# A change to a kernel

A Trainium2 kernel in raw Bass. Each change is traced through the code before it is run; then its result is given, and at the end why.

## The inputs

From the reference program:

~~~python
D_MODEL = 2048
BATCH = 1
SEQ = 256
DEPTH = 1
N_HEADS_ATTN = 8
HEAD_DIM = 128
N_IDX_HEADS = 16
IDX_DIM = 64
TOPK_MAX = 256
Q_BLOCK = 128
N_RET_HEADS = 8
RET_QK_DIM = 128
RET_V_DIM = 256
RET_CHUNK = 128
N_MEM = 256
N_MEM_HEADS = 4
MEM_HEAD_DIM = 256
D_FF = -(-8 * D_MODEL // (3 * 256)) * 256
ROPE_THETA = 10000.0
EPS = 1e-6
N_BRANCHES = 3
A_WIDTH = N_HEADS_ATTN * HEAD_DIM
IDX_Q_WIDTH = N_IDX_HEADS * IDX_DIM
RET_QK_WIDTH = N_RET_HEADS * RET_QK_DIM
RET_V_WIDTH = N_RET_HEADS * RET_V_DIM
MEM_WIDTH = N_MEM_HEADS * MEM_HEAD_DIM
COL_SIZES = (A_WIDTH, A_WIDTH, A_WIDTH, IDX_Q_WIDTH, IDX_DIM, N_IDX_HEADS,
             RET_QK_WIDTH, RET_QK_WIDTH, RET_V_WIDTH, RET_V_WIDTH, MEM_WIDTH, N_BRANCHES * D_MODEL)
COL_SPLITS = tuple(sum(COL_SIZES[:i + 1]) for i in range(len(COL_SIZES) - 1))
IN_COLS = sum(COL_SIZES)
DEPTH_2 = 2
N_A = DEPTH_2 // 2
N_B = DEPTH_2 - N_A
SSM_WIDTH = D_MODEL
SSM_GROUP = 16
SSM_GROUPS = SSM_WIDTH // SSM_GROUP
N_KV = 4
def setup_inputs(seed=0):
    out = dict(first_inputs(seed))
    for name, value in second_inputs(seed + 1).items():
        if name != "x":
            out[name + "_2"] = value
    return out
def setup_inputs(seed=0):
    import zlib
    import numpy as np
    out = dict(_drawn_inputs(seed))
    spreads = {}
    factors = {'g_mem': 6.442,
     'norm_g_2': 8.0,
     'mod_b_2': 8.0,
     'ssm_lam_re_2': 64.0,
     'ssm_lam_im_2': 3.712,
     'ssm_log_step_2': 4.01,
     'ssm_b_re_2': 5.117,
     'ssm_b_im_2': 4.981,
     'ssm_c_re_2': 5.218,
     'ssm_c_im_2': 5.082,
     'ssm_w_glu_2': 3.71,
     'ssm_b_glu_2': 8.0,
     'kv_norm_g_2': 8.0,
     'kv_mod_b_2': 8.0,
     'cmp_pe_2': 8.0,
     'cmp_w1_2': 2.725,
     'cmp_b1_2': 34.723,
     'cmp_b2_2': 64.0,
     'final_norm_g_2': 8.162}
    for name, (base, spread) in spreads.items():
        noise = np.random.default_rng([zlib.crc32(name.encode()), seed]).standard_normal(out[name].shape)
        drawn = base * np.exp(spread * noise) if base else spread * noise
        out[name] = __import__('jax').numpy.asarray(drawn.astype(out[name].dtype))
    for name, factor in factors.items():
        out[name] = (out[name] * factor).astype(out[name].dtype)
    return out
~~~

## The kernel

This version passes the check below. Parts that the changes do not touch are left out, as marked.

~~~python
from contextlib import ExitStack
import concourse.bass as bass
import numpy as np
from concourse import mybir
F32 = mybir.dt.float32
F32R = mybir.dt.float32r
I32 = mybir.dt.int32
ALU = mybir.AluOpType
ACT = mybir.ActivationFunctionType
AX = mybir.AxisListType.X
P = 128
S = 256
D = 2048
TT = S // P
KT = D // P
# ... lines 16 to 18 left out
N_ATT, N_IDX, N_RET, N_MEM = 8, 16, 8, 4
TOPK = min(256, S // 4)
FF_T = 5632 // P
NQ, NKV, HPG, HD = 16, 4, 4, 128
CMP_STRIDE, CMP_LEN = 16, 32
N_CMP = (S - CMP_LEN) // CMP_STRIDE + 1
# ... lines 25 to 29 left out
RING, UNIT = 4, 2048
HALF = UNIT // 2
LEAD = 2
CHUNK = 512
KG = 4
FF_PARTS = (24, FF_T - 24)
PIECES = ["s5_scale", "s5_shift", "s5_gate", "kv_shift", "kv_scale", "nsa_shift", "nsa_scale", "nsa_gate"]
# ... lines 37 to 47 left out
def with_mods(units, pieces):
    out, per = [], -(-len(units) // len(pieces))
    for n, piece in enumerate(pieces):
        part, done = units[n * per:(n + 1) * per], 0
        for j, unit in enumerate(part):
            want = min(KT, (j + 1) * KT // (len(part) - 4))
            out += [unit] + [("mod", piece, k) for k in range(done, want)]
            done = want
    return out
PLAN, B0, NB = [], {}, {}
# ... lines 58 to 74 left out
    B0[_name], NB[_name] = BANKS, _banks
# ... lines 76 to 119 left out
EARLY, CST = 2560, 898 + len(VECS) * KT
ARENA = 48, 64
O_ADDS = NKV * TT + 2 * NQ
def heads_in_turn(name, n, first=0):
    out = []
    for h in range(n + 2):
        out += [(name + "_logits", first + h)] * (h < n)
        out += [(name + "_turn", first + h - 1)] * (1 <= h <= n)
        out += [(name + "_values", first + h - 2)] * (h >= 2)
    return out
DUE_TURNS = []
ROPED = ("iq", "rq", "rk", "aq", "ak")
def spread(phase, tasks=()):
    out, done = [], 0
    units = segment(phase)
    n = sum(x[0] == "unit" for x in units)
    for step in units:
        out += [step]
        if step[0] == "unit":
            want = -(-len(tasks) * (step[2] + 1) // n)
            out += tasks[done:want]
            done = want
            for due in DUE_TURNS:
                due[0] -= 1
            while DUE_TURNS and DUE_TURNS[0][0] == 0:
                out += [DUE_TURNS.pop(0)[1]]
        elif step[2] == KT - 1:
            DUE_TURNS.append([2, ("mod_sum", step[1])])
            DUE_TURNS.append([3, ("mod_turn", step[1])])
    return out
def with_ropes(steps):
    out, due = [], []
    for s in steps:
        out += [s]
        if s[0] == "unit":
            out += [x for wait, x in due if wait == 0]
            due = [(wait - 1, x) for wait, x in due if wait]
            if s[1] == "ik":
                due += [(0, ("rope", "ik", 0))]
# ... lines 159 to 162 left out
def two_heads(steps):
    out = []
    for step in steps:
        out += [("idx", step[1]), ("idx", step[1] + 1)] if step[0] == "idx_pair" else [step]
    return out
# ... lines 168 to 182 stand in the diff
    return [("turn_" + kind, j) for j in js]
def between(steps, extra):
    out = []
    for step in steps:
        out += [step] + (extra.get(step[2], []) if step[0] == "unit" else [])
    return out
def nsa_steps():
    s = [("norm", "x3", j) for j in range(KT // 2)] + spread("kvt")
    s += [("cmp_hidden", 0), ("cmp_hidden", 1)]
    s += spread("kvn", [("hn", 0), ("hn", 1), ("cmp_out", 0), ("hn", 2), ("hn", 3), ("cmp_out", 1)])
    s += spread("nq", [("few_cut", "ngate"), ("ngate", 0), ("ngate_back", 0)])
# ... lines 194 to 196 left out
    for c in range(3 * NKV):
        g, br = divmod(c, 3)
        u = 4 * c + 1
        if br == 0:
# ... lines 201 to 204 left out
            continue
# ... lines 206 to 212 left out
    for step in spread("nz"):
# ... lines 214 to 238 left out
SIDE = {}
# ... lines 240 to 273 left out
class Steps:
    def __init__(self, eng, sem):
        self.eng, self.sem, self.n, self.i, self.stride = eng, sem, 0, None, 0
# ... lines 277 to 279 left out
    def wait(self):
        self.eng.wait_ge(self.sem, self.n if self.i is None else self.i * self.stride + self.n)
# ... lines 282 to 286 left out
def program(nc, A, out, x_kept):
    with ExitStack() as ctx:
        def sb(name, shape):
            return ctx.enter_context(nc.sbuf_tensor(name, shape, F32))
        def sem(name):
            return ctx.enter_context(nc.semaphore(name))
# ... lines 293 to 298 left out
        def r32(ap):
            return bass.AP(tensor=fast[ap.tensor.name][:].tensor, offset=ap.offset, ap=ap.ap)
        def as32(ap):
            return r32(ap).bitcast(F32)
        ring = two_types("ring", [P, RING, UNIT])
        hi = two_types("hi", [P, RING, UNIT])
        arena = [two_types("arena_low", [P, ARENA[0] * 256]), two_types("arena_high", [P, ARENA[1] * 256])]
        work = sb("work", [P, 7, CHUNK])
        early = sb("early", [P, EARLY])
        perms = early[:, 0:2 * P].rearrange("p (k m) -> p k m", k=2)
        w_iw = early[:, 256:512].rearrange("p (k n) -> p k n", k=KT)
        ropes = early[:, 512:1536].rearrange("p (k t) -> p k t", k=4)
        selbias = early[:, 1536:2048].rearrange("p (t s) -> p t s", t=TT)
        ikT = early[:, 2048:2560].rearrange("p (h s) -> p h s", h=2)
        w_ng = early[:, 0:768].rearrange("p (k n) -> p k n", k=KT)
# ... lines 314 to 343 left out
        def area(kb, n):
            piece, at = (0, kb) if kb < ARENA[0] else (1, kb - ARENA[0])
            return arena[piece][:, at * 256:at * 256 + n]
# ... lines 347 to 350 left out
        def pair(kb_hi, kb_lo, n=KT):
            return feats(kb_hi, n), feats(kb_lo, n)
        hT, memT, mem_in, x_in = pair(0, 16), pair(32, 48), tokens(64), tokens(80)
        mkT, mv, mqT, o_cT = feats(64, 8), tokens(72, 1024), feats(80, 8), pair(96, 104, 8)
        iqT, score, top = feats(32, 8), tokens(40, S), tokens(42, S)
        rqT, rkT, rv = feats(48, 8), feats(56, 8), tokens(64)
# ... lines 357 to 395 left out
        hkvT, hnT, cin = pair(0, 16), pair(64, 48), area(64, 4 * NKV * S).rearrange(
# ... lines 397 to 407 left out
        prob, probT = (0, 1), (2, 3)
        TMP = (4, 5, 6)
# ... lines 410 to 424 left out
        def stream_bank(b):
            return psum[:, b % 4, :]
        def side_bank(n):
            return psum[:, 4 + n % 4, :]
        landed = [sem(f"ring_half{s}_landed") for s in range(2 * RING)]
        units_done, first_tile_done = sem("units_done"), sem("first_tile_done")
        hi_made = sem("hi_made")
        cut_done = sem("cut_done")
        rounded = sem("rounded")
        evacuated = [sem(f"stream_bank{b}_evacuated") for b in range(4)]
        side_done = sem("side_done")
        side_read = [sem(f"side_bank{b}_read") for b in range(4)]
        consts_landed, x_landed = sem("consts_landed"), sem("x_landed")
        mem_landed = [sem(f"mem_tile{t}_landed") for t in range(TT)]
        decay_landed, rows_landed = sem("decay_landed"), sem("rows_landed")
        norm_squares, norm_mean, norm_root, norm_scaled = (sem("norm_" + n) for n in ("squares", "mean", "root", "scaled"))
        roped, idx_added = sem("roped"), sem("idx_added")
        head_max, head_exp, head_prob = sem("head_max"), sem("head_exp"), sem("head_prob")
        ret_var, ret_root, ret_gated = sem("ret_var"), sem("ret_root"), sem("ret_gated")
        res_mean, res_root, res_added = sem("res_mean"), sem("res_root"), sem("res_added")
        act_ready, trig_done, s5_ready = sem("c_act_ready"), sem("trig_done"), sem("s5_ready")
        act_steps, dve_steps, pool_steps = sem("act_steps"), sem("dve_steps"), sem("pool_steps")
        ang_ready, rope_ready = sem("ang_ready"), sem("rope_ready")
        mod_gain, gate_kept, gate_landed = sem("mod_gain"), sem("gate_kept"), sem("gate_landed")
        ssm_landed = [sem(f"ssm_in{b}_landed") for b in range(3)]
        ssm_prepared, ssm_u_ready = (sem("ssm_" + n) for n in ("prep", "u"))
        a_kept, raw_landed, raw_kept = sem("ssm_a_kept"), sem("ssm_raw_landed"), sem("ssm_raw_kept")
        mask_made = sem("ssm_mask_made")
        ssm_turns, ssm_frac, ssm_trig, ssm_fall = (sem("ssm_" + n) for n in ("turns", "frac", "trig", "fall"))
        ssm_in_done, ssm_prod, ssm_back, ssm_direct, ssm_y = (
            sem("ssm_" + n) for n in ("in", "prod", "back", "direct", "y"))
        cmp_vblock, v_zero, o_added = sem("cmp_vblock"), sem("v_zero"), sem("o_added")
        out_ready, out_stored = sem("out_ready"), sem("out_stored")
        late_landed, y_hi, y_cut, hn_hi, hn_cut = (sem(n) for n in ("late_landed", "y_hi", "y_cut", "hn_hi", "hn_cut"))
        s5_raw_landed, x_again_landed, final_row_landed = sem("s5_raw_landed"), sem("x_again_landed"), sem("final_row_landed")
# ... lines 460 to 470 stand in the diff
            return side_read[n % 4], n // 4 + 1
        def multiplied(phase, u):
            return units_done, 2 * POS[("unit", phase, u)] + 2
        def visited(step):
# ... lines 475 to 477 left out
        def emptied(b):
            of, count = EMPTIED[b]
            return evacuated[of], count
        def sides(phase, pair):
            b = (B0[phase] + 2 * pair) % 4
# ... lines 483 to 485 left out
        def ffn_place(phase, u):
            c = u // 8
            group = c + (phase == "ff1") * FF_GROUPS[0]
            return group, B0[phase] + 4 * c, work[:, 2 * (group % 2):2 * (group % 2) + 2, :]
        def act_tiles(x, j):
            return both(x, j - (j >= 2 * FF_GROUPS[0]) * 2 * FF_GROUPS[0])
        def last_banks(phase):
            return [emptied(B0[phase] + NB[phase] - 1 - i) for i in range(min(4, NB[phase]))]
        def last_reads(uses):
            return [read(n) for n in uses[-4:]]
# ... lines 496 to 510 left out
        def _(sp):
# ... lines 512 to 533 left out
            for turn in range(TURNS_FROM, TURNS_TO):
                for s in range(2 * RING):
                    sp.wait_ge(units_done, turn * (2 * RING) + (s + 1 - 2 * RING))
                    sp.wait_ge(cut_done, turn * (2 * RING) + (s + 1 - 2 * RING))
                    src = stored(turn * RING + s // 2, s % 2)
# ... lines 539 to 549 left out
        def _(pe):
# ... lines 551 to 706 left out
            def turn_low(n, a, ready):
                bank = free_side(n)
                pe.wait_ge(*ready)
                for at, frm in enumerate((0, 1, 2)):
                    mm = pe.transpose(bank[:, at * P:(at + 1) * P], work[:, prob[a % 2], frm * P:(frm + 1) * P], ident[:, :])
# ... lines 712 to 720 left out
            def side(step):
                kind, n = step[0], SIDE[step]
                if kind == "norm":
                    tag, j = step[1:]
                    if j % 2 == 0:
                        pe.wait_ge(norm_scaled, 4 * (TT * NORMS[tag] + 1) + j // 2 + 1)
                    turn_tokens({"mem": mem_in, "x": x_in}.get(tag, xn), j, n)
                elif kind == "mod_sum":
# ... lines 729 to 748 stand in the diff
                elif kind == "idx":
                    h = step[1]
                    if h % 2:
# ... lines 752 to 757 stand in the diff
                            rows = slice(64 * r, 64 * r + 64)
                            mm = pe.matmul(rows_of(bank, t), iqT[rows, h // 2, t * P:(t + 1) * P],
                                           ikT[rows, r, 0:(t + 1) * P], start=True, stop=True)
                            if t == 1:
# ... lines 762 to 773 left out
                elif kind == "att_logits":
                    if step[1] == 0:
                        pe.wait_ge(roped, ROPE[("rope", "ak", 3)] + 1)
# ... lines 777 to 784 left out
                elif kind == "mem_values":
# ... lines 786 to 788 left out
                    pe.wait_ge(*read(SIDE[("mem_turn", h)]))
# ... lines 790 to 998 left out
        def _(act):
# ... lines 1000 to 1042 left out
            def local(step):
                if step[0] == "hn":
                    part = slice(4 * step[1], 4 * step[1] + 4)
                    act.activation(r32(hnT[0][:, part, :]), hnT[1][:, part, :], ACT.Copy).then_inc(hn_hi, 1)
# ... lines 1047 to 1051 left out
                elif step[0] == "angles":
                    for which in range(2):
                        act.wait_ge(ang_ready, which + 1)
                        did(act.activation(ropes[:, 2 * which + 1, :], rope_ang[which], ACT.Sin,
                                           scale=turn_sign[:, which:which + 1]))
                        did(act.activation(rope_abs, rope_ang[which], ACT.Abs))
                        did.wait()
                        act.activation(ropes[:, 2 * which, :], rope_abs, ACT.Sin, scale=-1.0,
                                       bias=half_pi[:, 0:1]).then_inc(rope_ready, 1)
# ... lines 1061 to 1071 stand in the diff
                    if step[1] == 0:
                        act.activation(s5_dt, s5_raw[:, 2, :], ACT.Exp).then_inc(s5_ready, 1)
                    if step[1] != 2:
                        return
                    act.wait_ge(s5_ready, 2)
                    did(act.activation(s5_sin, s5_thr, ACT.Sin))
                    act.activation(s5_sin2, s5_thr, ACT.Sin, scale=0.5).then_inc(trig_done, 1)
            def exps(a, src, dst, scale):
                at = 16 + 8 * (a % 2)
                did(act.activation(dst[0], src[0], ACT.Exp, bias=stat[:, at + 2:at + 3], scale=scale,
                                   accum_out=stat[:, at + 4:at + 5]))
                return act.activation(dst[1], src[1], ACT.Exp, bias=stat[:, at + 3:at + 4], scale=scale,
                                      accum_out=stat[:, at + 5:at + 6])
            def copy_bank(phase, b, dst, func=ACT.Copy):
                act.activation(dst, stream_bank(B0[phase] + b), func).then_inc(evacuated[(B0[phase] + b) % 4], 1)
            T_DST = {"mk": mkT, "mq": mqT, "su": uT, "sz": zT[1], "nq": qT}
            N_DST = {"mv": mv, "av": av, "rv": rv}
            def cut(g, i=None, per=0):
                if g >= UNITS or PLAN[g][0] == "mod" or PLAN[g][1] == "cw":
                    return
                for h in range(2):
                    value = 16 * (g // RING + 1)
                    act.wait_ge(landed[(2 * g + h) % (2 * RING)], value if i is None else i * (per // RING * 16) + value)
# ... lines 1095 to 1100 stand in the diff
                n = (phase == "fo1") * 4 * TT + TT * c + t
                if n:
                    act.wait_ge(res_squares, n)
                at = 32 + 4 * t + c
                act.activation(work[:, TMP[0], :], y[:, t, c * CHUNK:(c + 1) * CHUNK], ACT.Square,
                               accum_out=stat[:, at:at + 1]).then_inc(res_squares, 1)
            def wo_square(c, t):
                b = B0["wo"] + 2 * c + t
                if c or t:
                    act.wait_ge(res_squares, TT * c + t)
                act.activation(work[:, TMP[0], :], stream_bank(b), ACT.Square,
                               accum_out=stat[:, 32 + 4 * t + c:33 + 4 * t + c]).then_inc(res_squares, 1)
            def last_of_wo(t):
                act.wait_ge(*((first_tile_done, ENDS["wo"]) if t == 0 else multiplied("wo", 15)))
                wo_square(3, t)
            def last_of_fo1(t):
                act.wait_ge(*emptied(B0["fo1"] + 6 + t))
                square("fo1", 3, t)
            def keep_gate(n):
                piece = PIECES.index(("s5_gate", "nsa_gate")[n])
                act.wait_ge(*read(SIDE[("mod_turn", piece)]))
# ... lines 1122 to 1125 left out
                act.dma_start((row, nsa_row)[n], x_kept[n:n + 1, :].broadcast_to([P, D])).then_inc(gate_landed, 16)
            def wide_copy(phase, pair, dst):
                act.wait_ge(*multiplied(phase, 2 * pair + 1))
                act.activation(two(dst), sides(phase, pair)[1], ACT.Copy).then_inc(wide_copied, 1)
            def swap(phase, pair):
# ... lines 1131 to 1136 stand in the diff
                    ins = act.activation(work[at:at + half, TMP[2], :], work[other:other + half, TMP[r % 2], :], ACT.Copy)
                    if at + half < P:
                        did(ins)
                ins.then_inc(rope_swapped, 1)
            def unit(phase, u):
                if phase in ROPED and u % 2:
                    r = ROPE[("rope", phase, u // 2)]
                    if r >= 2:
                        act.wait_ge(roped, r - 1)
                    wide_copy(phase, u // 2, work[:, TMP[r % 2], :])
                elif phase in ("mq", "nq") and u % 2:
                    wide_copy(phase, u // 2, both(T_DST[phase], u // 2))
                elif phase == "kvt" and u % 2 and u < 8:
                    if u >= 4:
                        act.wait_ge(cin_made, u // 2 - 1)
                    wide_copy(phase, u // 2, work[:, TMP[u // 2 % 2], :])
                elif phase == "kvt" and u % 2:
                    wide_copy(phase, u // 2, both(ksT if u < 12 else kwT, (u // 2) % 2))
                elif phase in T_DST and u % 2:
                    act.wait_ge(*multiplied(phase, u))
                    copy_bank(phase, u // 2, both(T_DST[phase], u // 2), ACT.Silu if phase == "sz" else ACT.Copy)
# ... lines 1158 to 1170 stand in the diff
                    for t in range(TT):
                        copy_bank(phase, 2 * c + t, N_DST[phase][:, t, c * CHUNK:(c + 1) * CHUNK])
                elif phase == "rg" and u % 4 == 3:
                    act.wait_ge(*multiplied(phase, u))
# ... lines 1175 to 1177 left out
                    for t in range(TT):
                        copy_bank(phase, 2 * c + t, work[:, TMP[t], :], ACT.Silu)
                elif phase == "wo" and u % 4 == 3 and u < 15:
                    c = u // 4
                    act.wait_ge(*multiplied(phase, u))
                    for t in range(TT):
                        wo_square(c, t)
                elif phase == "mix" and u % MIX_HALF + 1 in MIX_GATES:
                    m = 6 * (u // MIX_HALF) + MIX_GATES.index(u % MIX_HALF + 1)
                    b = B0["mix"] + 4 * m
                    act.wait_ge(*multiplied(phase, u))
                    for t in range(TT):
                        act.wait_ge(*emptied(b + t + 2 - 8))
                        act.activation(work[:, (m % 2) * 2 + t, :], stream_bank(b + t),
                                       ACT.Sigmoid).then_inc(evacuated[(b + t) % 4], 1)
                elif phase in ("ff0", "ff1") and u % 8 == 3:
                    group, b, made = ffn_place(phase, u)
                    act.wait_ge(*multiplied(phase, u))
                    if group >= 2:
                        act.wait_ge(*written(SIDE[turns_of(group - 2)[1]]))
                    for t in range(TT):
                        copy_bank(phase, b - B0[phase] + t, made[:, t, :], ACT.Silu)
                elif phase == "fo0" and (u + 1) % (FF_PARTS[0] // KG) == 0:
                    act.wait_ge(*multiplied(phase, u))
# ... lines 1202 to 1204 left out
                elif phase == "fo1" and (u + 1) % (FF_PARTS[1] // KG) == 0 and u + 1 < FF_PARTS[1]:
                    c = u // (FF_PARTS[1] // KG)
                    for t in range(TT):
                        act.wait_ge(*emptied(B0[phase] + 2 * c + t))
                        square(phase, c, t)
                elif phase == "glu" and u % 2:
                    act.wait_ge(*multiplied(phase, u))
                    b = u // 2
                    for c in range(2):
                        ins = act.activation(work[:, b % 4, c * S:(c + 1) * S], stream_bank(B0["glu"] + b)[:, c * S:(c + 1) * S],
# ... lines 1215 to 1236 left out
            def side(step):
                kind, n = step[0], SIDE[step]
                done = side_read[n % 4]
                if kind == "norm":
# ... lines 1241 to 1245 left out
                    for c in range(2):
                        k = 2 * j + c
                        part = side_bank(n)[:, c * S:(c + 1) * S]
                        ins = act.activation(r32(dst[0][:, k, :]), part, ACT.Identity, scale=gain[:, k:k + 1],
                                             bias=0.0 if shift is None else shift[:, k:k + 1])
                        if tag == "x3":
                            gain2, shift2 = gains[:, 2, k:k + 1], modv[:, PIECES.index("nsa_shift"), k:k + 1]
                            ins = act.activation(hnT[1][:, k, :], part, ACT.Identity, scale=gain2, bias=shift2)
# ... lines 1254 to 1280 left out
                elif kind.endswith("_turn") and kind != "mod_turn":
                    a = HEADS[(kind[:3] + "_logits", step[1])]
                    act.wait_ge(*written(n))
                    if a >= 2:
                        act.wait_ge(*written(SIDE[VALUES[a - 2]]))
                    width = {"cmp_turn": 2 * P, "mem_turn": 2 * S}.get(kind, LOW)
                    act.activation(work[:, probT[a % 2], 0:width], side_bank(n)[:, 0:width], ACT.Copy).then_inc(done, 1)
                elif kind == "turn_act":
                    act.wait_ge(*written(n))
                    act.activation(r32(act_tiles(actT[0], step[1])), side_bank(n), ACT.Copy).then_inc(rounded, 1)
                elif kind in ("mem_values", "att_values", "turn_y", "turn_mix", "turn_o"):
# ... lines 1292 to 1294 left out
                    if kind == "att_values":
                        act.activation(r32(dst[:, j, :]), side_bank(n)[:, 0:S], ACT.Copy).then_inc(rounded, 1)
                    else:
                        act.activation(r32(both(dst, j)), side_bank(n), ACT.Copy).then_inc(rounded, 1)
                    if kind == "mem_values" and j == N_MEM - 1:
# ... lines 1300 to 1303 left out
                elif kind == "mod_sum":
                    act.wait_ge(*written(n))
                    act.activation(sums_of(step[1])[:, 0:CHUNK], side_bank(n), ACT.Copy).then_inc(done, 1)
                elif kind == "s5_rows":
                    act.wait_ge(*written(n))
                    act.activation(aT, side_bank(n)[0:64, 0:2 * P], ACT.Copy).then_inc(done, 1)
                    act.wait_ge(*read(n))
                    act.dma_start(a_wide.rearrange("c (q r) n -> (c q) r n", r=32),
                                  aT.unsqueeze(1).broadcast_to([64, 32, 2 * P])).then_inc(a_kept, 16)
                elif kind == "cmp_hidden":
                    act.wait_ge(*written(n))
                    act.activation(hid[:, step[1], :], side_bank(n)[:, 0:NKV * N_CMP], ACT.Gelu_apprx_tanh).then_inc(done, 1)
# ... lines 1316 to 1325 stand in the diff
                                   ACT.Sigmoid).then_inc(done, 1)
            def steps(todo):
                for step in todo:
                    for x in visited(step):
                        cut(POS[x] + LEAD)
# ... lines 1331 to 1342 left out
            squares("mem", mem_in, tokens(0)[:, 0, :], mem_landed)
# ... lines 1344 to 1353 left out
            act.wait_ge(*written(SIDE[("mod_turn", MIX_PIECE + 1)]))
# ... lines 1355 to 1455 left out
        def _(dve):
            did = Steps(dve, dve_steps)
            def then(ins):
                did(ins)
                did.wait()
# ... lines 1461 to 1570 left out
            def maximum(a, src, scale):
                at = 16 + 8 * (a % 2)
                if scale == HD ** -0.5:
                    for t in range(TT):
                        did(dve.tensor_reduce(stat[:, at + t:at + t + 1], rows_of(src, t), AX, ALU.max))
                    did.wait()
# ... lines 1577 to 1579 left out
            def top_k(step):
                if step[0] == "topk":
                    t, part = step[1:]
                    if (t, part) == (0, 0):
                        dve.wait_ge(idx_added, N_IDX)
# ... lines 1585 to 1595 left out
            def rope(step):
                r = ROPE[step]
                phase, b = step[1:]
                w = 1 if phase in ("ik", "iq") else 0
                heads = 1 if phase == "ik" else 2
                raw, swapped = (work[:, TMP[k], 0:heads * S].rearrange("p (h t) -> p h t", h=heads) for k in (r % 2, 2))
                cos, sin = (ropes[:, 2 * w + k, :].unsqueeze(1).broadcast_to([P, heads, S]) for k in range(2))
                if r == 0:
                    dve.wait_ge(rope_ready, 2)
                if phase == "ik":
# ... lines 1606 to 1618 stand in the diff
            def local(step):
                if step[0] == "rms":
                    dve.wait_ge(x_landed, 16)
                    for t in range(TT):
                        rms("x", x_in, x_in, t)
# ... lines 1624 to 1628 left out
                    pass
                elif step[0] == "hn":
                    q = step[1]
                    dve.wait_ge(hn_hi, q + 1)
                    whole, top_part = (x[:, 4 * q:4 * q + 4, :] for x in (hnT[1], hnT[0]))
# ... lines 1634 to 1640 stand in the diff
                    next(states_parts)
                else:
                    top_k(step)
            def flat2(ap):
                return ap.rearrange("p (t s) -> p t s", t=TT)
            def side(step):
                kind, n = step[0], SIDE[step]
                done = side_read[n % 4]
                if kind == "norm":
# ... lines 1650 to 1652 left out
                    for c in range(2):
                        k = 2 * j + c
                        part, hi_k, lo_k = side_bank(n)[:, c * S:(c + 1) * S], dst[0][:, k, :], dst[1][:, k, :]
                        if shift is None:
                            ins = dve.scalar_tensor_tensor(out=r32(lo_k), in0=part, scalar=gain[:, k:k + 1], in1=as32(hi_k),
                                                           op0=ALU.mult, op1=ALU.subtract)
                        else:
                            did(dve.tensor_scalar(lo_k, part, gain[:, k:k + 1], shift[:, k:k + 1], ALU.mult, ALU.add))
                    if shift is not None:
                        did.wait()
                        ins = dve.tensor_tensor(r32(both(dst[1], j)), both(dst[1], j), as32(both(dst[0], j)), ALU.subtract)
                    ins.then_inc(done, 1)
                elif kind == "turn_act":
                    dve.wait_ge(rounded, ROUNDED[step] + 1)
                    top_part, low_part = (act_tiles(x, step[1]) for x in actT)
                    dve.tensor_tensor(r32(low_part), side_bank(n), as32(top_part), ALU.subtract).then_inc(done, 1)
                elif kind in ("mem_values", "att_values", "turn_y", "turn_mix", "turn_o"):
# ... lines 1670 to 1672 left out
                    if kind == "att_values":
                        dve.tensor_tensor(r32(dst[1][:, j, :]), side_bank(n)[:, 0:S], as32(dst[0][:, j, :]),
                                          ALU.subtract).then_inc(done, 1)
                    else:
                        dve.tensor_tensor(r32(both(dst[1], j)), side_bank(n), as32(both(dst[0], j)), ALU.subtract).then_inc(done, 1)
# ... lines 1678 to 1685 left out
                elif kind == "idx":
# ... lines 1687 to 1690 left out
                    for t in range(TT):
                        keys = score[:, t, 0:(t + 1) * P]
                        ins = dve.scalar_tensor_tensor(out=keys, in0=rows_of(work[:, prob[h % 2], :], t),
# ... lines 1694 to 1752 left out
                elif kind == "cmp_out" and step[1] == 1:
# ... lines 1754 to 1760 left out
                    for h in range(HPG):
                        ins = dve.tensor_copy(v_blocks[32 * h:32 * h + N_CMP, :, h * P:(h + 1) * P], v_tmp[0:N_CMP, :, :])
# ... lines 1763 to 1819 left out
            def unit(phase, u):
# ... lines 1821 to 1828 left out
                elif phase == "kvt" and u % 2 and u < 8:
# ... lines 1830 to 1834 left out
                    for half in range(2):
                        pe_ = cmp_pe[:, j, half * CMP_STRIDE:(half + 1) * CMP_STRIDE]
                        ins = dve.tensor_tensor(
# ... lines 1838 to 1854 left out
                elif phase == "mix" and u % MIX_HALF + 1 in MIX_ENDS:
# ... lines 1856 to 1859 left out
                    for t in range(TT):
# ... lines 1861 to 1865 left out
                        else:
                            dve.tensor_tensor(gate, stream_bank(b + t), gate, ALU.mult).then_inc(mix_part, 1)
                            dve.wait_ge(mix_part, c * 4 + (br - 1) * 2 + t + 1)
                            dve.wait_ge(*emptied(b - 4 + t))
                            dve.tensor_tensor(dst, dst, gate, ALU.add).then_inc(evacuated[(b + t) % 4], 1)
                elif phase in ("ff0", "ff1") and u % 8 == 7:
                    _, b, made = ffn_place(phase, u)
                    dve.wait_ge(*multiplied(phase, u))
                    for t in range(TT):
                        dve.wait_ge(*emptied(b + t))
                        dve.tensor_tensor(made[:, t, :], stream_bank(b + 2 + t), made[:, t, :],
                                          ALU.mult).then_inc(evacuated[(b + 2 + t) % 4], 1)
                elif phase == "wo" and u % 4 == 3 and u < 15:
                    dve.wait_ge(*multiplied(phase, u))
                    for t in range(TT):
                        times_gain(0, u // 4, t)
                elif phase == "glu" and u % 2:
                    b = u // 2
                    sig = work[:, b % 4, :]
# ... lines 1885 to 1888 left out
                    then(dve.tensor_scalar(r32(top_part), whole, 1.0, None, ALU.mult))
                    dve.tensor_tensor(r32(whole), whole, as32(top_part), ALU.subtract).then_inc(evacuated[(B0["glu"] + b) % 4], 1)
# ... lines 1891 to 1893 left out
            def cut(g, i=None, per=0, per_hi=0, halves_=(0, 1)):
                if g >= UNITS:
                    return
                if PLAN[g][1] == "cw":
                    dve.wait_ge(cut_done, 2 * g)
                    dve.nop().then_inc(cut_done, 2)
                    return
                for h in halves_:
                    cols = slice(h * HALF, (h + 1) * HALF)
                    slot = ring[:, g % RING, cols]
# ... lines 1904 to 1909 stand in the diff
                    sums = sums_of(piece)[:, cols]
                    value = 16 * (g // RING + 1)
                    dve.wait_ge(landed[(2 * g + h) % (2 * RING)], value if i is None else i * (per // RING * 16) + value)
                    if k == 0 and piece in SUMS_BEFORE:
                        dve.wait_ge(*written(SIDE[("mod_turn", SUMS_BEFORE[piece])]))
                    dve.wait_ge(cut_done, 2 * g if i is None else i * (2 * per) + 2 * g)
                    if k == 0:
                        ins = dve.tensor_scalar(sums, slot, c_act[:, k:k + 1], None, ALU.mult)
                    else:
                        ins = dve.scalar_tensor_tensor(out=sums, in0=slot, scalar=c_act[:, k:k + 1], in1=sums,
                                                       op0=ALU.mult, op1=ALU.add)
                    ins.then_inc(cut_done, 1)
            def mod_vec(piece, n):
                dve.wait_ge(*written(n))
                sums = side_bank(n).rearrange("p (k c r) -> p c k r", k=4, c=4)[:, :, :, 0]
# ... lines 1925 to 1937 left out
            def times_gain(n, c, t):
# ... lines 1939 to 1941 left out
                if n == 0:
                    b = B0["wo"] + 2 * c + t
                    dve.tensor_tensor(y[:, t, cols], stream_bank(b), row[:, cols], ALU.mult).then_inc(evacuated[b % 4], 1)
# ... lines 1945 to 2005 left out
            def modulation(row_, gain, scale, n):
                ins = dve.scalar_tensor_tensor(out=gains[:, row_, :], in0=modv[:, PIECES.index(scale), :], scalar=1.0,
# ... lines 2008 to 2029 left out
            def skip(cc):
                b = y_bank(cc)
                dve.wait_ge(ssm_y, cc + 1)
                ins = dve.scalar_tensor_tensor(out=by_parity(uT[:, cc, :]), in0=ssm_u[cc % 2],
# ... lines 2034 to 2058 left out
            def back_sums():
                for part in range(2):
                    x = back_q[0][:, :, part, :]
                    ins = dve.tensor_tensor(x, x, back_q[1][:, :, 1 - part, :], ALU.add)
# ... lines 2063 to 2168 left out
def kernel(**inputs):
# ... lines 2170 to 2174 left out
    cols, at = {}, 0
    for name, n in (("aq", 1024), ("ak", 1024), ("av", 1024), ("iq", 1024), ("ik", 64), ("iw", 16), ("rq", 1024),
                    ("rk", 1024), ("rv", 2048), ("rg", 2048), ("mq", 1024), ("ga", D), ("gb", D), ("gc", D)):
        cols[name] = w[:, at:at + n]
# ... lines 2179 to 2208 left out
    for g, (kind, name, u) in enumerate(ORDER):
# ... lines 2210 to 2235 left out
    w_iw = cols["iw"].reshape(KT, P, N_IDX).transpose(1, 0, 2).reshape(P, -1)
    w_ng = qg[:, NQ * HD:NQ * HD + 3 * NQ].reshape(KT, P, 3 * NQ).transpose(1, 0, 2).reshape(P, -1)
# ... lines 2238 to 2245 left out
    step = np.repeat(x["ssm_log_step_2"][0][:, None], 64, 1)
# ... lines 2247 to 2250 left out
    for part, name in enumerate(("ssm_b_re_2", "ssm_b_im_2")):
# ... lines 2252 to 2256 left out
    for part, name in enumerate(("ssm_c_re_2", "ssm_c_im_2")):
# ... lines 2258 to 2275 left out
~~~

## The check

Each version is built for the chip and then run in the instruction-level simulator with its race detector on. The run must end, and the outputs must be finite and agree with the reference within bounds. A version can fail by a data race, a semaphore race, a deadlock, NaN or inf, wrong values, a read of memory that it has not written, or a refusal by the build. The simulator fills memory that was never written with NaN and refuses most reads of bytes that still belong to an earlier tile.

## Change 1, to the kernel above

~~~diff
--- before.py
+++ after.py
@@ -168,15 +168,15 @@
 def mixer_steps():
     att = heads_in_turn("att", N_ATT)
     ret = [x for h in range(N_RET + 1) for x in [("ret_scores", h)] * (h < N_RET) + [("ret_values", h - 1)] * (h > 0)]
-    idx = [("idx_w", 0), ("idx_w_back", 0)] + [("idx_pair", h) for h in range(0, N_IDX, 2)]
+    idx = [("idx_w_back", 0)] + [("idx_pair", h) for h in range(0, N_IDX, 2)]
     topk = [("topk", t, r) for t in range(TT) for r in range(TOPK // 16)] + [("topk_end",)]
     s = [("norm", "mem", j) for j in range(KT // 2)] + spread("mk", [("rms", "x"), ("angles",)])
     x_norm = [("norm", "x", j) for j in range(KT // 2)]
     params = [("s5_params", part) for part in range(5)]
     s += spread("mv", x_norm[:2] + params[:1] + x_norm[2:4] + params[1:2] + x_norm[4:6] + params[2:3] + x_norm[6:] + params[3:])
     s += spread("mq")
-    r = (spread("ik") + spread("iq", heads_in_turn("mem", N_MEM) + [("few_cut", "idx_w")]))
-    r += two_heads(spread("rq", idx[:6])) + two_heads(spread("rk", idx[6:])) + spread("rv", topk)
+    r = (spread("ik") + spread("iq", heads_in_turn("mem", N_MEM)))
+    r += two_heads(spread("rq", idx[:5])) + two_heads(spread("rk", idx[5:])) + spread("rv", topk)
     r += spread("aq", ret[:6]) + spread("ak", ret[6:12]) + spread("av", ret[12:] + [("s5_params", 5), ("s5_rows",)])
     return s + with_ropes(r) + spread("rg", att)
 def turned(kind, *js):
@@ -460,11 +460,17 @@
         consts_made, res_squares = sem("consts_made"), sem("res_squares")
         few_hi, few_cut = sem("few_hi"), sem("few_cut")
         wide_copied, rope_swapped, cin_made = (sem(n) for n in ("wide_copied", "rope_swapped", "cin_made"))
+        ik_copied = sem("ik_copied")
         glu_gate, sel_ready, ssm_gelu = sem("glu_gate"), sem("sel_ready"), sem("ssm_gelu")
         pos_landed, s5_params, mix_part = sem("pos_landed"), sem("s5_params"), sem("mix_part")
         p_cmp = work[:, TMP[0], 0:2 * P]
-        few_w = {"idx_w": (w_iw, N_IDX, area(44, 512), area(46, 512)), "ngate": (w_ng, 3 * NQ, area(16, 1024), area(20, 1024))}
-        few = {"idx_w": work[:, probT[0], 0:S], "ngate": work[:, TMP[2], 0:S]}
+        few_w = {"ngate": (w_ng, 3 * NQ, area(16, 1024), area(20, 1024))}
+        few = {"idx_w": early[:, 0:S], "ngate": work[:, TMP[2], 0:S]}
+        def ik_parts(of, g, h):
+            cols = of[:, g % RING, h * HALF:(h + 1) * HALF].rearrange("p (k n) -> p k n", n=P)
+            return cols, cols[:, :, 64:64 + N_IDX]
+        def iw_half(h):
+            return w_iw[:, h * KT // 2:(h + 1) * KT // 2, :]
         def written(n):
             return side_done, n + 1
         def read(n):
@@ -729,20 +735,19 @@
                     mod_sum(step[1], n)
                 elif kind == "mod_turn":
                     mod_turn(step[1], n)
-                elif kind in ("idx_w", "ngate"):
-                    src = hT if kind == "idx_w" else hnT
+                elif kind == "ngate":
                     _, m, top_part, low_part = few_w[kind]
                     bank = free_side(n)
-                    pe.wait_ge(few_cut, 1 if kind == "idx_w" else 2)
+                    pe.wait_ge(few_cut, 1)
                     for k in range(KT):
                         for x, (w, part) in enumerate(((top_part, 0), (top_part, 1), (low_part, 0))):
-                            mm = pe.matmul(bank[:, 0:S], r32(w[:, k * m:k * m + P]), r32(src[part][:, k, :]),
+                            mm = pe.matmul(bank[:, 0:S], r32(w[:, k * m:k * m + P]), r32(hnT[part][:, k, :]),
                                            start=(k == 0 and x == 0), stop=(k == KT - 1 and x == 2))
                     mm.then_inc(side_done, 1)
                 elif kind in ("idx_w_back", "ngate_back"):
                     m = N_IDX if kind == "idx_w_back" else 3 * NQ
                     bank = free_side(n)
-                    pe.wait_ge(*read(SIDE[(kind[:5], 0)]))
+                    pe.wait_ge(*(emptied(B0["ik"]) if kind == "idx_w_back" else read(SIDE[("ngate", 0)])))
                     for t in range(TT):
                         mm = pe.transpose(bank[:, t * m:(t + 1) * m], few[kind[:5]][0:m, t * P:(t + 1) * P], ident[0:m, 0:m])
                     mm.then_inc(side_done, 1)
@@ -752,6 +757,7 @@
                         return
                     if h == 0:
                         pe.wait_ge(roped, ROPE[("rope", "iq", 3)] + 1)
+                        pe.wait_ge(ik_copied, 1)
                     banks = [free_side(n), free_side(n + 1)]
                     for t in range(TT):
                         for r, bank in enumerate(banks):
@@ -1061,11 +1067,8 @@
                         act.wait_ge(rope_ready, which + 1)
                 elif step[0] == "few_cut":
                     w, m, top_part, _ = few_w[step[1]]
-                    if step[1] == "ngate":
-                        act.wait_ge(late_landed, 16)
-                        act.wait_ge(*multiplied("kvn", 7))
-                    else:
-                        act.wait_ge(*multiplied("mv", 7))
+                    act.wait_ge(late_landed, 16)
+                    act.wait_ge(*multiplied("kvn", 7))
                     act.activation(r32(top_part[:, 0:KT * m]), w.rearrange("p k n -> p (k n)"), ACT.Copy).then_inc(few_hi, 1)
                 elif step[0] == "s5_params":
                     act.wait_ge(s5_raw_landed, 16)
@@ -1095,6 +1098,12 @@
                     if g >= RING:
                         value = 2 * (g - RING) + h + 1
                         act.wait_ge(units_done, value if i is None else i * (2 * per) + value)
+                    if PLAN[g][1] == "ik":
+                        own, other = ik_parts(hi, g, h)
+                        did(act.activation(r32(own), ik_parts(ring, g, h)[0], ACT.Copy))
+                        did.wait()
+                        act.activation(r32(other), iw_half(h), ACT.Copy).then_inc(hi_made, 1)
+                        continue
                     cols = slice(h * HALF, (h + 1) * HALF)
                     act.activation(r32(hi[:, g % RING, cols]), ring[:, g % RING, cols], ACT.Copy).then_inc(hi_made, 1)
             def square(phase, c, t):
@@ -1131,6 +1140,8 @@
                 r = ROPE[("rope", phase, pair)]
                 act.wait_ge(*emptied(B0[phase] + 2 * pair))
                 act.wait_ge(roped, r)
+                if (phase, pair) == ("iq", 0):
+                    act.activation(ikT[64:128, 1, :], ikT[0:64, 0, :], ACT.Copy).then_inc(ik_copied, 1)
                 half = 32 if phase == "iq" else 64
                 for at in range(0, P, half):
                     other = at + half if at // half % 2 == 0 else at - half
@@ -1158,13 +1169,11 @@
                 elif phase == "ik":
                     act.wait_ge(*multiplied(phase, u))
                     b = B0[phase]
-                    did(act.activation(work[:, TMP[0], 0:S], stream_bank(b)[:, 0:S], ACT.Copy))
-                    for at in range(0, P, 32):
-                        other = at + 32 if at // 32 % 2 == 0 else at - 32
-                        ins = act.activation(work[at:at + 32, TMP[2], 0:S], stream_bank(b)[other:other + 32, 0:S], ACT.Copy)
-                        if at + 32 < P:
-                            did(ins)
-                    ins.then_inc(evacuated[b % 4], 1)
+                    did(act.activation(few["idx_w"][0:N_IDX, :], stream_bank(b)[64:64 + N_IDX, 0:S], ACT.Copy))
+                    did(act.activation(work[0:64, TMP[0], 0:S], stream_bank(b)[0:64, 0:S], ACT.Copy))
+                    did(act.activation(work[0:32, TMP[2], 0:S], stream_bank(b)[32:64, 0:S], ACT.Copy))
+                    did.wait()
+                    act.activation(work[32:64, TMP[2], 0:S], stream_bank(b)[0:32, 0:S], ACT.Copy).then_inc(evacuated[b % 4], 1)
                 elif phase in N_DST and u % 4 == 3:
                     act.wait_ge(*multiplied(phase, u))
                     c = u // 4
@@ -1316,10 +1325,9 @@
                 elif kind == "cmp_out" and step[1] == 0:
                     act.wait_ge(*written(n))
                     act.activation(kcT, side_bank(n)[:, 0:NKV * N_CMP], ACT.Identity, bias=b2_col).then_inc(done, 1)
-                elif kind in ("idx_w", "ngate"):
+                elif kind == "ngate":
                     act.wait_ge(*written(n))
-                    m = N_IDX if kind == "idx_w" else 3 * NQ
-                    act.activation(few[kind][0:m, :], side_bank(n)[0:m, 0:S], ACT.Copy).then_inc(done, 1)
+                    act.activation(few[kind][0:3 * NQ, :], side_bank(n)[0:3 * NQ, 0:S], ACT.Copy).then_inc(done, 1)
                 elif kind == "ngate_back":
                     act.wait_ge(*written(n))
                     act.activation(gates.rearrange("p t n -> p (t n)"), side_bank(n)[:, 0:TT * 3 * NQ],
@@ -1606,13 +1614,13 @@
                     dve.wait_ge(*emptied(B0[phase]))
                 else:
                     dve.wait_ge(rope_swapped, r)
+                if phase == "ik":
+                    raw, swapped, cos, sin = raw[0:64], swapped[0:64], cos[0:64], sin[0:64]
                 did(dve.tensor_tensor(raw, raw, cos, ALU.mult))
                 did(dve.tensor_tensor(swapped, swapped, sin, ALU.mult))
                 did.wait()
                 if phase == "ik":
-                    did(dve.tensor_tensor(ikT[0:64, 0, :], raw[0:64, 0, :], swapped[0:64, 0, :], ALU.add))
-                    dve.tensor_tensor(ikT[64:128, 1, :], raw[64:128, 0, :], swapped[64:128, 0, :],
-                                      ALU.add).then_inc(roped, 1)
+                    dve.tensor_tensor(ikT[0:64, 0, :], raw[:, 0, :], swapped[:, 0, :], ALU.add).then_inc(roped, 1)
                 else:
                     dst = {"iq": iqT, "aq": aqT, "ak": akT, "rq": rqT, "rk": rkT}[phase]
                     dve.tensor_tensor(dst[:, 2 * b:2 * b + 2, :], raw, swapped, ALU.add).then_inc(roped, 1)
@@ -1634,7 +1642,7 @@
                     dve.tensor_tensor(r32(whole), whole, as32(top_part), ALU.subtract).then_inc(hn_cut, 1)
                 elif step[0] == "few_cut":
                     w, m, top_part, low_part = few_w[step[1]]
-                    dve.wait_ge(few_hi, 1 if step[1] == "idx_w" else 2)
+                    dve.wait_ge(few_hi, 1)
                     dve.tensor_tensor(r32(low_part[:, 0:KT * m]), w.rearrange("p k n -> p (k n)"),
                                       as32(top_part[:, 0:KT * m]), ALU.subtract).then_inc(few_cut, 1)
                 elif step[0] == "s5_params":
@@ -1904,6 +1912,11 @@
                     if PLAN[g][0] == "unit":
                         value = 2 * HI[g] - 1 + h
                         dve.wait_ge(hi_made, value if i is None else i * (2 * per_hi) + value)
+                        if PLAN[g][1] == "ik":
+                            (own, other), (own_hi, other_hi) = (ik_parts(x, g, h) for x in (ring, hi))
+                            then(dve.tensor_tensor(r32(own), own, as32(own_hi), ALU.subtract))
+                            dve.tensor_tensor(r32(other), iw_half(h), as32(other_hi), ALU.subtract).then_inc(cut_done, 1)
+                            continue
                         dve.tensor_tensor(r32(slot), slot, as32(hi[:, g % RING, cols]), ALU.subtract).then_inc(cut_done, 1)
                         continue
                     _, piece, k = PLAN[g]
~~~

### Trace

1. Hunks in order.
   - `mixer_steps`: `idx_w` and its `few_cut` leave. `idx` has 9 entries, split 5 and 4.
   - Names: `ik_copied` is new; `few["idx_w"]` moves to `early[:, 0:256]`; `ik_parts` and `iw_half` are new.
   - PE: the `idx_w` matmuls go, `few_cut` is awaited at 1, `idx_w_back` waits on `emptied(B0["ik"])`, and idx waits on `ik_copied`.
   - ACT `few_cut`: ngate only.
   - ACT `cut`: two writes into `hi` for ik.
   - `swap`: copies `ikT` from partitions 0:64 to 64:128.
   - ACT unit ik: three copies, a wait, then a fourth.
   - ACT side: the `idx_w` evacuation goes.
   - DVE rope: ik on 64 partitions. DVE `few_hi` is awaited at 1.
   - DVE `cut`: two subtractions for ik.

2. Shapes in `ik_parts`. HALF is 1024, so `"p (k n) -> p k n", n=P` gives k = 8, and `own` is [128, 8, 128]. `cols[:, :, 64:64 + N_IDX]` is [128, 8, 16]. `iw_half(0)` is `w_iw[:, 0:8, :]` and `iw_half(1)` is `w_iw[:, 8:16, :]`, each [128, 8, 16]. They match. A slot holds 2048 = 16 x 128 columns, so one ik unit covers all k. Columns 64:80 of each k become output rows 64:80.

3. Can the two ACT writes to `hi` land in the wrong order? `did(...)` counts the first and `did.wait()` precedes the second, which alone carries `hi_made`. Each half still makes one increment, so the value `2 * HI[g] - 1 + h` keeps its meaning. `continue` skips only the ordinary copy. This closes.

4. DVE cut, half 0. It waits on `hi_made`, and by then ACT's read of `ring` is finished, because `did.wait()` came before the incrementing instruction. The first subtraction leaves finite rubbish in columns 64:80, since `hi` there already holds iw. `then(...)` waits, and `iw_half(h) - other_hi` overwrites exactly those columns. One `cut_done` per half remains. Both outputs go through `r32`, so both float32r operands are written as such. This closes.

5. Is `w_iw` landed when ACT reads it? The read now comes at the ik cut, LEAD = 2 units ahead, so late in mq. The removed `few_cut` read it with only `multiplied("mv", 7)` in front, a PE count. Its landing wait must therefore be elsewhere; the initial loads and `consts_landed` waits are left out. The ik cut also follows mv's units in program order. DVE inherits the order through `hi_made`. Nothing printed contradicts it.

6. ik unit. PSUM partitions 64:80 go to `early[0:16, 0:256]`; 0:64 goes to `work` TMP[0]; 32:64 goes to 0:32 of TMP[2]. `did.wait()` then precedes the copy 0:32 to 32:64, which increments `evacuated`. All four copies are complete at that increment. ACT may read PSUM at fp32. PE's `emptied(B0["ik"])` therefore covers `few["idx_w"]`, and `few[kind[:5]][0:16, t*128:(t+1)*128]` with `ident[0:16, 0:16]` reads only written bytes.

7. `early[:, 0:256]` is also `perms`. Is it still read? The printed swap is done by ACT copies between halves, and no printed line reads `perms`. Later `w_ng = early[:, 0:768]` overwrites it. That load also covers the start of `ropes` at 512, used up to ak, so it has to follow ropes much later than `idx_w_back`. The exact place of that load is left out.

8. DVE rope for ik. `raw`, `swapped`, `cos` and `sin` are all cut to 0:64, shapes [64, 1, 256]. For half = 32 the pairs are 0 with 32, as in step 6. TMP[0] and TMP[2] are written on 0:64 only and read there only. The sum goes to `ikT[0:64, 0, :]` with one `roped`, so the later counts stand: ik is r = 0 and the first iq pair is r = 1.

9. The copy in `swap("iq", 0)`. `act.wait_ge(roped, r)` with r = 1 is met by ik's increment, so `ikT[0:64, 0, :]` is complete. The destination 64:128, index 1, is what PE reads with `rows` 64:128 and `ikT[rows, r, ...]` for r = 1. `pe.wait_ge(ik_copied, 1)` orders it. The swap precedes `roped` for (iq, 0), so PE's two waits are both reachable together.

10. Schedule shift. In rq, `want = ceil(5(u+1)/8)`: u = 0 gives `idx_w_back`, u = 1 gives the first pair. Formerly `ceil(6(u+1)/8)` put the first pair after u = 2. Does the rope for iq pair 3 still come before it? PE waits on `ROPE[("rope", "iq", 3)] + 1`. `with_ropes` emits an entry of wait w after the (w+1)-th following unit, directly behind that unit and before its tasks. With wait 0 or 1 the rope follows rq unit 0 or 1, both ahead of the pair. With wait 2 it would follow rq unit 2, ACT and DVE would meet the pair's side step first, and a deadlock would result. The lines that set w are left out. ik uses 0.

11. `idx_w_back` after rq unit 0: the ik bank is evacuated long before, in the iq phase. This closes. iq has 8 units, so the mem heads' six triples still finish inside iq; `idx[5:]` keeps 4 pairs for rk.

12. Side numbering. One side use vanishes. `SIDE[step]` feeds `side_bank(n)`, `written(n)` and `read(n)` alike, and idx takes `free_side(n)` and `free_side(n + 1)` as separate banks, so parity does not matter. `few_hi` and `few_cut` now have a single producer, ngate, and are awaited at 1 on both DVE and PE.

13. Numbers. The side product used top by hi, top by lo and low by hi. The stream also has hi and lowered ring parts against the hT pair; its matmul lines are left out, but ik scores already depended on that precision. Rows 80:128 of the output are never read.

14. Weighing. No fault is established. The riskiest new access is the early first idx pair against the iq ropes, closed if the rope delay is at most 1. Among memory accesses it is PE's read of `few["idx_w"]`, closed by `did.wait()` before the `evacuated` increment. The forecast is a pass, with deadlock from the moved pair as the main remaining doubt.

Verdict before the run: it passes the check (chance of passing: 80 in 100).

### Result

The version passed the check. It also gave the right result on a Trainium2 chip.

## Why change 1 passed

A near version read memory that it had not written, or went out of bounds:

~~~text
RuntimeError: Attempt to read data for sbuf tensor ring_parts (id: 7) accessed memory that's potentially conflicting with
  - ring (line 295, 
~~~

From that version to this one:

~~~diff
--- before.py
+++ after.py
@@ -469,5 +469,5 @@
         def ik_parts(of, g, h):
             cols = of[:, g % RING, h * HALF:(h + 1) * HALF].rearrange("p (k n) -> p k n", n=P)
-            return cols[:, :, 0:64], cols[:, :, 64:64 + N_IDX]
+            return cols, cols[:, :, 64:64 + N_IDX]
         def iw_half(h):
             return w_iw[:, h * KT // 2:(h + 1) * KT // 2, :]
@@ -1915,6 +1915,5 @@
                         if PLAN[g][1] == "ik":
                             (own, other), (own_hi, other_hi) = (ik_parts(x, g, h) for x in (ring, hi))
-                            did(dve.tensor_tensor(r32(own), own, as32(own_hi), ALU.subtract))
-                            did.wait()
+                            then(dve.tensor_tensor(r32(own), own, as32(own_hi), ALU.subtract))
                             dve.tensor_tensor(r32(other), iw_half(h), as32(other_hi), ALU.subtract).then_inc(cut_done, 1)
                             continue
~~~

The easiest place to break was the coverage of the ik slots under the fast name. `r32` builds its access patterns on `fast[ap.tensor.name]`, a second tensor. The message shows that `ring_parts` is tracked apart from `ring`, yet may conflict with it.

A slot half holds 8 blocks of 128 columns. `iw_half(h)` fills only 64:80 of each. The line `return cols, cols[:, :, 64:64 + N_IDX]` makes `own` all 128 columns, so `dve.tensor_tensor(r32(own), own, as32(own_hi), ALU.subtract)` also rewrites 80:128 under the fast name. The second subtraction then replaces 64:80, ordered by `then(...)`.

The near version returned `cols[:, :, 0:64]`. Its two subtractions wrote 0:64 and 64:80, leaving 48 of every 128 columns written last under `ring`. Its run stopped on a read of `ring_parts` conflicting with `ring`. The reader is likely the PE product of ik over full blocks; those matmul lines are left out and the message does not name the instruction. The `did` plus `did.wait()` pair became `then`, which does the same two calls, so width is the only real difference. The rule is inferred from the message and the repair: in the simulator, bytes that a matmul reads under one name must last have been written under that name. The chip run was right for this version only; the near version on a chip was not run.

The trace in hindsight. The forecast was right. Step 4 comes nearest: "Both outputs go through r32". With step 2's `own` of [128, 8, 128] that closes the risk, but the trace never says that columns 80:128 need the wide `own`, and step 14 ranks other accesses as riskiest.

Step 11 is false in "six triples": `heads_in_turn("mem", N_MEM)` gives rounds of 1, 2, 3, 3, 2, 1, that is 12 entries with two triples.

Steps 5, 7, 10 and 13 rested on left-out lines: the landing wait of `w_iw`, the later load of `w_ng`, the rope delay, and the stream products. The pass settles these doubts for this build, the moved first idx pair included.

To carry over. When a change builds a matmul operand piecewise through a second-dtype name over the same bytes, check that the pieces cover every column the matmul reads under that name, padding columns included, not just the columns whose results are used.
